# A change to a kernel

A Trainium2 kernel in raw Bass. Each change is traced through the code before it is run; then its result is given, and at the end why.

## The inputs

From the reference program:

~~~python
D_MODEL = 1024
BATCH = 1
SEQ = 512
DEPTH = 1
CHUNK = 64
N_LEFT_CHUNKS = 8
BAND = (N_LEFT_CHUNKS + 1) * CHUNK
A_HEADS = 8
A_HEAD_DIM = 64
A_WIDTH = A_HEADS * A_HEAD_DIM
REL_CLIP = 256
B_HEADS = 8
B_HEAD_DIM = 64
B_WIDTH = B_HEADS * B_HEAD_DIM
IDX_HEADS = 8
IDX_DIM = 32
TOPK_MAX = 256
Q_BLOCK = 128
ROPE_THETA = 500000.0
ROT_DIM_B = B_HEAD_DIM // 4
ROT_DIM_IDX = IDX_DIM // 4
EPS = 1e-6
NEG = -1e30
SPLIT_SIZES = (
    A_WIDTH, A_WIDTH, A_WIDTH, A_WIDTH,
    B_WIDTH, B_HEAD_DIM, B_HEAD_DIM, B_WIDTH,
    IDX_HEADS * IDX_DIM, IDX_DIM, IDX_HEADS,
    D_MODEL, D_MODEL,
)
IN_WIDTH = sum(SPLIT_SIZES)
DEPTH_2 = 2
N_MIXERS = 2
N_A_LAYERS = (DEPTH_2 + 1) // 2
N_B_LAYERS = DEPTH_2 // 2
HG_HEADS = 6
HG_KDIM = 128
HG_VDIM = 128
HG_CHUNK = 64
HG_F = HG_HEADS * HG_KDIM
HG_V = HG_HEADS * HG_VDIM
MLA_HEADS = 6
MLA_Q_LORA = 384
MLA_KV_LORA = 256
MLA_NOPE = 128
MLA_ROPE = 64
MLA_QK = MLA_NOPE + MLA_ROPE
MLA_VDIM = 128
ROPE_THETA_2 = 10000.0
MIX_W = 768
def setup_inputs(seed=0):
    out = dict(first_inputs(seed))
    for name, value in second_inputs(seed + 1).items():
        if name != "x":
            out[name + "_2"] = value
    return out
def setup_inputs(seed=0):
    import zlib
    import numpy as np
    out = dict(_drawn_inputs(seed))
    spreads = {}
    factors = {'norm_gain': 3.452,
     'b_merge': 8.0,
     'rel_bias': 5.569,
     'mix_norm_g_2': 3.402,
     'ffn_norm_g_2': 2.84,
     'mem_norm_g_2': 8.0,
     'mem_q_norm_g_2': 8.0,
     'mem_k_norm_g_2': 8.0,
     'conv_b_2': 2.913,
     'hg_lb_logits_2': 2.902,
     'hg_out_norm_g_2': 4.622,
     'mla_qa_norm_g_2': 8.0,
     'mla_kva_norm_g_2': 8.0,
     'mla_q_norm_g_2': 8.0,
     'mla_k_norm_g_2': 8.0}
    for name, (base, spread) in spreads.items():
        noise = np.random.default_rng([zlib.crc32(name.encode()), seed]).standard_normal(out[name].shape)
        drawn = base * np.exp(spread * noise) if base else spread * noise
        out[name] = __import__('jax').numpy.asarray(drawn.astype(out[name].dtype))
    for name, factor in factors.items():
        out[name] = (out[name] * factor).astype(out[name].dtype)
    return out
~~~

## The kernel

This version passes the check below. Parts that the changes do not touch are left out, as marked.

~~~python
import itertools
from contextlib import ExitStack
import numpy as np
import concourse.bass as bass
from concourse import mybir
F32 = mybir.dt.float32
F32R = mybir.dt.float32r
I32 = mybir.dt.int32
I8 = mybir.dt.int8
ALU = mybir.AluOpType
ACT = mybir.ActivationFunctionType
P = 128
# ... lines 13 to 15 left out
KD = D // P
# ... lines 17 to 27 left out
HG = 6
LEVELS = [64, 32, 16, 8, 4, 2, 1]
MLH = 6
FF = 22
RING = 4
SPLIT = 2
# ... lines 34 to 43 left out
class Job:
    def __init__(self, slabs, banks, kts, empties):
        self.slabs, self.banks, self.kts, self.empties = slabs, banks, kts, empties
        self.done = slabs[-1] + 1
    def bank(self, t=0):
        return PLACE[self.banks[t]]
def plan_stream():
    jobs, emptied, place, before, n, u, at_ = {}, [], [], [], 0, 0, 0
    count = {"act": 0, "dve": 0}
    latest = {}
    def add(name, nslab, nbank, kts, who, among=(0, 1, 2, 3)):
        nonlocal n, u, at_
        jobs[name] = Job(list(range(n, n + nslab)), list(range(u, u + nbank)), kts, who)
        n += nslab
        for _ in range(nbank):
            count[who] += 1
            emptied.append((who, count[who]))
            b = among[at_ % len(among)]
            at_ = at_ % len(among) + 1
            place.append(b)
            before.append(latest.get(b))
            latest[b] = u
            u += 1
# ... lines 67 to 89 left out
    for k in range(HG):
        add(f"hf{k}", 1, 1, KD, "act")
    for k in range(HG):
        add(f"hq{k}", 1, 1, KD, "act")
    for k in range(2):
        add(f"hv{k}", 4, NT, KD, "act")
# ... lines 96 to 102 stand in the diff
            add(f"wo{l}{k}", 1, 1, KD, "dve")
        for k in range(FF):
            add(f"ua{l}_{k}", 1, 1, KD, "dve")
            add(f"ub{l}_{k}", 1, 1, KD, "dve")
        for k in range(KD):
            add(f"dn{l}{k}", 3, 1, FF, "dve")
    ffn(0)
    assert at_ % 4 == 0
# ... lines 111 to 127 left out
    return jobs, emptied, place, before, n
JOBS, EMPTIED, PLACE, BEFORE, NSLAB = plan_stream()
NSLAB = -(-(NSLAB + SPLIT) // RING) * RING
# ... lines 131 to 133 left out
def plan_heads():
    plan, idx, groups = {}, 0, {}
    for group, names, parts, m, nt in (("mk", [f"mk{l}{k}" for l in range(2) for k in range(2)], 1, 2, MEM // P),
                                       ("qm0", ["qm00", "qm01"], 1, 2, NT), ("ho", [f"ho{h}" for h in range(HG)], 1, 1, NT),
# ... lines 138 to 148 left out
HEADS, GROUPS = plan_heads()
# ... lines 150 to 155 left out
def build(nc, stream, xt_in, memt_in, pars, convp, consts, rope_tabs, toep, masks8, resets, cz_in, pos_in, out):
    with ExitStack() as ctx:
# ... lines 158 to 163 left out
        def sem(name):
            return ctx.enter_context(nc.semaphore(name))
# ... lines 166 to 182 left out
        TMP = at("TMP", [P, 2, TOK], 110)
# ... lines 184 to 216 left out
        YH = at("YH", [P, KD, TOK], A0 + 0, F32R)
        YL = at("YL", [P, KD, TOK], A0 + 16, F32R)
        HB = at("HB", [P, HG, TOK], A0 + 0)
        HKQ = at("HKQ", [P, 2 * HG, TOK], A0 + 20)
        HK, HQ = HKQ[:, 0:HG, :], HKQ[:, HG:2 * HG, :]
        HV = at("HV", [P, NT, HG * P], A0 + 44)
        HGT = at("HGT", [P, HG, TOK], A0 + 56)
# ... lines 224 to 256 left out
        DBS = ctx.enter_context(nc.psum_tensor("DB", [P, 4, TOK], F32))
        SC = [bank(f"SC{i}") for i in range(2)]
        TB = bank("TB")
        OB = bank("OB")
        DB = [DBS[:, i, :] for i in range(4)] + [TB[:, :]]
# ... lines 262 to 272 left out
        def col(name, i=0):
            c = COLS[name][0] + i
            return PAR[:, c:c + 1]
        raw_in = [sem(f"raw_in{i}") for i in range(RING)]
# ... lines 277 to 279 left out
        act_emptied = sem("act_emptied")
# ... lines 281 to 317 left out
        o_out = sem("o_out")
# ... lines 319 to 322 left out
        hs_std = sem("hs_std")
        hs_done = sem("hs_done")
# ... lines 325 to 339 left out
        ang_done = sem("ang_done")
        sin_done = sem("sin_done")
        sin_neg = sem("sin_neg")
        dve_chain = sem("dve_chain")
        act_chain = sem("act_chain")
        arena_free = sem("arena_free")
# ... lines 346 to 356 stand in the diff
        GROUP0 = {"a": 0, "b": 4, "m0": 8, "l": 10, "m1": 16}
        def flipped(s):
            if s["kind"][0] == "m":
                return DB[1].rearrange("p (e w) -> p e w", e=2), PT[:, 0, :].rearrange("p (e w) -> p e w", e=2)
            return DBS[:, 0:2, 0:s["w"]], PT[:, :, 0:s["w"]]
        def steps_a():
            for p in range(4):
                for i in range(NT):
                    for e in range(2):
# ... lines 366 to 368 left out
                        yield dict(qk=[(QA[r, p, P * i:P * i + P], KA[r, p, 0:w])], w=w,
# ... lines 370 to 373 left out
        def steps_b():
            for p in range(4):
                for i in range(NT):
                    for e in range(2):
# ... lines 378 to 380 left out
                        yield dict(qk=[(QB[r, p, P * i:P * i + P], KBT[r, 0:w])], w=w,
# ... lines 382 to 385 left out
        def steps_m(l):
            q = QM if l == 0 else QM1
            for p in range(2):
                for i in range(NT):
                    for e in range(2):
                        r = slice(DH * e, DH * e + DH)
                        h = 2 * p + e
                        yield dict(qk=[(q[r, p, P * i:P * i + P], MKT[l][r, p, :])], w=MEM,
# ... lines 394 to 397 left out
        def steps_l():
            for j in range(0, MLH, 2):
                for i in range(NT):
                    for e in range(2):
                        h, r = j + e, HALF[e]
                        w = P * (i + 1)
                        yield dict(qk=[(QN[:, h, P * i:P * i + P], KN[:, h, 0:w]),
# ... lines 405 to 409 left out
        segments, g = {}, 0
        for name, it in (("ab", list(steps_a()) + list(steps_b())), ("m0", list(steps_m(0))),
                         ("l", list(steps_l())), ("m1", list(steps_m(1)))):
            for s in it:
                s["g"], s["group"] = g, GROUP0[s["kind"]] + s["grp"]
                s["score"] = SCORE[name][g % len(SCORE[name])]
                s["scored"] = g - g % 2 + 2 - len(SCORE[name])
                g += 1
            two, first_group = name in ("ab", "l"), it[0]["group"]
            for s in it:
                s["left"] = s["group"] - (two and s["group"] > first_group)
            segments[name] = list(zip(it[0::2], it[1::2]))
        block = ctx.enter_context(nc.Block())
        @block.sync
        def _(sp):
            for k in range(0, KD, 2):
                sp.dma_start(X[:, k, :], xt_in[k]).then_inc(x_in[k], 16)
            for j in range(RING):
# ... lines 428 to 432 left out
            with sp.Fori(1, NSLAB // RING) as it:
                for j in range(RING):
                    sp.wait_ge(lo_done, it * RING + (j - RING + 1))
                    sp.dma_start(RAW[:, j, :], stream[bass.ds(it * RING + j, 1)].rearrange("o p n -> (o p) n")
                                 ).then_inc(raw_in[j], 16)
            for m in range(KD):
                sp.wait_ge(dve_emptied, EMPTIED[JOBS[f"dn1{m}"].banks[0]][1])
# ... lines 440 to 442 left out
        def _(pool):
            def low(j, n):
                s = j % SPLIT
                pool.wait_ge(hi_done, n + 1)
                nc.gpsimd.tensor_tensor(WL[:, s, :], RAW[:, j, :], WH[:, s, :].bitcast(F32),
                                        ALU.subtract).then_inc(lo_done, 1)
            def lows(first, end):
                a, b = -(-first // RING), end // RING
                for n in range(first, a * RING):
                    low(n % RING, n)
                with pool.Fori(a, b) as it:
                    for j in range(RING):
                        low(j, it * RING + j)
                for n in range(b * RING, end):
                    low(n % RING, n)
# ... lines 458 to 464 stand in the diff
                for l in range(8):
                    e = SB[:, l % 2, :]
                    if l >= 2:
                        pool.wait_ge(lv_x, 9 * h + l - 1)
                    elif h:
                        pool.wait_ge(lv_x, 9 * h - 2 * (l == 0))
                    if l < 7:
                        m = LEVELS[l]
                        bv = b.rearrange("p (n s m) -> p n s m", s=2, m=m)
                        ev = e.rearrange("p (n s m) -> p n s m", s=2, m=m)
                        ref = bv[:, :, 0, m - 1:m].broadcast_to([P, TOK // (2 * m), m])
                        nc.gpsimd.tensor_tensor(ev[:, :, 1, :], bv[:, :, 1, :], ref, ALU.subtract)
                        nc.gpsimd.tensor_tensor(ev[:, :, 0, :], ref, bv[:, :, 0, :], ALU.subtract).then_inc(lv_e, 1)
                    else:
# ... lines 479 to 489 stand in the diff
            mm = nc.tensor.matmul
            def wait_empty(u):
                if BEFORE[u] is not None:
                    who, c = EMPTIED[BEFORE[u]]
                    pe.wait_ge(act_emptied if who == "act" else dve_emptied, c)
            def feature_job(*args, **kw):
                for _ in feature_tiles(*args, **kw):
                    pass
            def feature_tiles(name, hi, lo, n=TOK, xready=None, inputs=None):
                job = JOBS[name]
                u = job.banks[0]
                wait_empty(u)
                o = DB[job.bank()][:, 0:n]
                for k in range(job.kts):
                    sl = job.slabs[k // 8]
                    s, c = sl % SPLIT, slice(P * (k % 8), P * (k % 8) + P)
                    if k % 8 == 0:
                        pe.wait_ge(lo_done, sl + 1)
                    if xready is not None:
                        pe.wait_ge(xl_done, xready + k + 1)
                    if inputs is not None:
                        pe.wait_ge(*inputs(k))
                    mm(o, WH[:, s, c], hi(k), start=(k == 0), stop=False)
                    mm(o, WH[:, s, c], lo(k), start=False, stop=False)
                    last = mm(o, WL[:, s, c], hi(k), start=False, stop=(k == job.kts - 1))
                    if k % 8 == 7 or k == job.kts - 1:
                        last.then_inc(slab_used, 1)
                    yield
            def packed_job(name, operands):
                for _ in packed_tiles(name, operands):
                    pass
            def packed_tiles(name, operands):
                job = JOBS[name]
                sl = job.slabs[0]
                s = sl % SPLIT
                pe.wait_ge(lo_done, sl + 1)
                for a, (hi, lo) in enumerate(operands):
                    wait_empty(job.banks[a])
                    o = DB[job.bank(a)][:, :]
# ... lines 529 to 536 left out
                    yield
# ... lines 538 to 540 left out
            def token_tiles(name, hi, lo, n, tiles=NT, xready=None):
                job = JOBS[name]
                per = job.kts // len(job.slabs)
                for j, sl in enumerate(job.slabs):
                    pe.wait_ge(lo_done, sl + 1)
                    s = sl % SPLIT
                    for kk in range(per):
# ... lines 548 to 550 left out
                        for t in range(tiles):
                            if k == 0:
                                wait_empty(job.banks[t])
# ... lines 554 to 561 left out
            def xh(k):
                return XH[:, k, :]
            def xl(k):
# ... lines 565 to 576 left out
            def norm_sum(q, n=TOK):
                pe.wait_ge(acc_done, ACC[q] + (KD - 1 if q in SQB else 1))
                sum_cols(SC[0], PB[:, 0 if q in SQB else 2, 0:n], ONES[:, 0:1]).then_inc(ss_done, 1)
            def norm_spread(q, n=TOK):
                pe.wait_ge(rs_ready, q + 1)
                spread(SC[1], RS[:, 0:n]).then_inc(rs_spread, 1)
            def attention(seg, banks_read, beside=None, pieces=1):
                n = len(seg)
                for wait in banks_read:
                    pe.wait_ge(*wait)
                for k in range(n + 3):
                    if k < n:
                        pair = seg[k]
                        if pair[0]["scored"] > 0:
                            pe.wait_ge(bm_done, pair[0]["scored"])
                        for a in range(len(pair[0]["qk"])):
                            for s in pair:
                                last = mm(s["score"][:, 0:s["w"]], *s["qk"][a], start=(a == 0), stop=(a == len(s["qk"]) - 1))
                                if a == len(s["qk"]) - 1:
                                    last.then_inc(qk_done, 1)
                    for _ in range(pieces if beside is not None and k >= 2 else 0):
                        next(beside, None)
                    if k >= 3:
                        pair = seg[k - 3]
                        pe.wait_ge(pt_done, pair[0]["g"] // 2 + 1)
                        if pair[0]["first"] and pair[1]["left"]:
                            pe.wait_ge(o_out, pair[1]["left"])
                        nv = len(pair[0]["v"])
                        _, pt = flipped(pair[0])
                        for t in range(nv):
                            for e, s in enumerate(pair):
                                last = mm(s["o"], s["v"][t], pt[:, e, P * t:P * t + P], start=(t == 0), stop=(t == nv - 1))
                        last.then_inc(pv_done, 1)
                    if 2 <= k < n + 2:
                        pair = seg[k - 2]
                        if pair[0]["g"]:
                            pe.wait_ge(pt_done, pair[0]["g"] // 2)
                        tb, _ = flipped(pair[0])
                        for e, s in enumerate(pair):
                            pe.wait_ge(nrm_done, s["g"] + 1)
                            for t in range(s["w"] // P):
                                last = nc.tensor.transpose(tb[:, e, P * t:P * t + P], PROB[s["g"] % 4][:, P * t:P * t + P], IDENT)
                        last.then_inc(tr_done, 1)
# ... lines 620 to 624 left out
            def emptied(name):
                return act_emptied, EMPTIED[JOBS[name].banks[-1]][1]
# ... lines 627 to 641 left out
            def head_spread(name, bank_=None):
                q = HEADS[name][0]
                pe.wait_ge(hs_bc, q + 1)
                if q >= 2 and name[:2] != "ho":
                    pe.wait_ge(hs_done, q - 1)
# ... lines 647 to 649 left out
                spread(bank_ if bank_ is not None else (SC[1], OB)[q % 2], src[:, 0:n]).then_inc(hs_rb, 1)
# ... lines 651 to 655 left out
            pe.wait_ge(*emptied("vbiw"))
# ... lines 657 to 670 left out
            fill = ["qa2", "qa3", "ka0", "ka1", "ka2", "ka3"]
# ... lines 672 to 683 left out
            for g in ("qb", "ga", "gb"):
                for k in range(4):
                    feature_job(f"{g}{k}", xh, xl)
                    if g == "gb":
                        rotate(4 + k, ROTB, QB[:, k, :], emptied(f"qb{k}"))
            pe.wait_ge(roped, 8)
            pe.wait_ge(irelu_done, n)
            pe.wait_ge(*emptied("va"))
            attention(segments["ab"], [emptied("gb3")], itertools.chain(*(feature_tiles(f"za{k}", xh, xl) for k in range(KD))), 2)
            assert JOBS["zb0"].bank() != 3
            for k in range(KD):
                feature_job(f"zb{k}", xh, xl)
                if k == 0:
                    pe.wait_ge(o_out, 8)
# ... lines 698 to 722 left out
            for k in range(HG):
                feature_job(f"hf{k}", xh, xl, xready=XLB[3] if k == 0 else None)
                if k == 1:
                    for a in range(4):
                        head_sum("mk", a)
                if k == 2:
                    for a in range(4):
                        head_spread(f"mk{a // 2}{a % 2}")
            for k in range(HG):
# ... lines 732 to 738 stand in the diff
                for l in range(10):
                    if h == 1 and l in (0, 1):
                        head_sum("qm0", l)
                    elif h >= 2 and l == 2:
                        head_sum("ho", h - 2)
                    if n >= 2:
                        pe.wait_ge(lv_cp, n - 1)
                    o = SC[n % 2]
                    pe.wait_ge(lv_w, n + 1)
                    for t in range(NT):
# ... lines 749 to 752 left out
                        elif l == 7:
                            last = mm(o[:, c], HK[:, h, c], HQ[:, h, c], start=True, stop=True)
                    if l == 8:
                        for a, (j, i) in enumerate(((0, 1), (1, 2), (2, 3))):
                            mm(o[:, P * a:P * a + P], KX[:, P * j:P * j + P], QX[:, P * i:P * i + P], start=True, stop=True)
                        last = mm(o[:, 3 * P:4 * P], KX2[:, 0, :], QX[:, 2 * P:3 * P], start=True, stop=True)
                    if l == 9:
                        mm(o[:, 0:P], KX2[:, 1, :], QX[:, 3 * P:4 * P], start=True, stop=True)
                        last = mm(o[:, P:2 * P], KX2[:, 2, :], QX[:, 3 * P:4 * P], start=True, stop=True)
# ... lines 762 to 768 stand in the diff
                            next(job, None)
                pe.wait_ge(lv_cp, n)
                if h:
                    pe.wait_ge(ho_out, h)
                slot = {(0, 1): 0, (1, 2): 1, (2, 3): 2, (0, 2): 3, (1, 3): 4, (0, 3): 5}
                for i in range(NT):
                    for j in range(i + 1):
# ... lines 776 to 794 stand in the diff
                pe.drain().then_inc(arena_free, 1)
                norm_sum(ni)
                norm_spread(ni)
                ja = JOBS[f"ua{l}_0"]
                s0, u0 = ja.slabs[0], ja.banks[0]
                d0 = EMPTIED[BEFORE[u0]][1]
                with pe.Fori(0, FF // 2) as it:
                    for j in range(4):
                        pe.wait_ge(dve_emptied, it * 4 + (d0 + j))
                        pe.wait_ge(lo_done, it * 4 + (s0 + j + 1))
                        s = (s0 + j) % SPLIT
                        for k in range(KD):
                            c = slice(P * k, P * k + P)
                            o = DB[j][:, :]
                            if j == 0:
                                pe.wait_ge(xl_done, XLB[ni] + k + 1)
                            mm(o, WH[:, s, c], xh(k), start=(k == 0), stop=False)
                            mm(o, WH[:, s, c], xl(k), start=False, stop=False)
                            last = mm(o, WL[:, s, c], xh(k), start=False, stop=(k == KD - 1))
                        last.then_inc(slab_used, 1)
                jd = JOBS[f"dn{l}0"]
                s0, u0 = jd.slabs[0], jd.banks[0]
                d0 = EMPTIED[BEFORE[u0]][1]
                with pe.Fori(0, KD // 4) as it:
                    for j in range(4):
                        pe.wait_ge(dve_emptied, it * 4 + (d0 + j))
                        o = DB[j][:, :]
                        for k in range(FF):
                            sl = s0 + 3 * j + k // 8
                            s, c = sl % SPLIT, slice(P * (k % 8), P * (k % 8) + P)
                            if k % 8 == 0:
                                pe.wait_ge(lo_done, it * 12 + (sl + 1))
                            if j == 0:
                                pe.wait_ge(g_done, FF * l + k + 1)
                            mm(o, WH[:, s, c], GH[:, k, :], start=(k == 0), stop=False)
                            mm(o, WH[:, s, c], GL[:, k, :], start=False, stop=False)
                            last = mm(o, WL[:, s, c], GH[:, k, :], start=False, stop=(k == FF - 1))
                            if k % 8 == 7 or k == FF - 1:
# ... lines 833 to 839 stand in the diff
                feature_job(f"cq{k}", xh, xl, xready=XLB[5] if k == 0 else None)
            for k in range(2):
                feature_job(f"ckv{k}", xh, xl)
            feature_job("kpe", xh, xl)
            for k in range(3):
                head_sum("cq", 0, k)
            feature_job("qm10", xh, xl)
# ... lines 847 to 849 left out
            feature_job("qm11", xh, xl)
            head_spread("ckv")
            cq, ckv = (lambda j: CQH[:, j, :], lambda j: CQL[:, j, :]), (lambda j: CKH[:, j, :], lambda j: CKL[:, j, :])
            pe.wait_ge(hs_done, HEADS["cq"][0] + 1)
# ... lines 854 to 872 left out
            pe.wait_ge(hs_done, HEADS["ckv"][0] + 1)
            ukn0, ukn1 = packed_tiles("ukn0", [ckv] * 4), packed_tiles("ukn1", [ckv] * 2)
            uv0, uv1 = token_tiles("uv0", *ckv, 384), token_tiles("uv1", *ckv, 384)
            def turn(k):
                rotate(9 + k, ROTM, QR[:, k, :], (hs_done, HEADS[f"qn{2 * k + 1}"][0] + 1))
# ... lines 878 to 880 left out
            next(ukn0)
            head_sum("qn", 4, 1)
            for _ in ukn0:
                pass
            pe.wait_ge(hs_std, HEADS["qn5"][0] + 1)
            pe.wait_ge(kpe_sq, 1)
            sum_cols(SC[0][:, 72:76], PB[:, 2, :], BONES[:, 0:1]).then_inc(kpe_ss, 1)
# ... lines 888 to 911 left out
            pe.wait_ge(hs_done, HEADS["kn5"][0] + 1)
# ... lines 913 to 916 left out
        def _(act):
            A = nc.scalar.activation
            split_next = [0]
            def high(n, turn=0, turns=0):
                if n >= SPLIT:
                    act.wait_ge(slab_used, turn * turns + (n - SPLIT + 1))
                act.wait_ge(raw_in[n % RING], turn * (16 * turns // RING) + 16 * (n // RING + 1))
                A(WH[:, n % SPLIT, :], RAW[:, n % RING, :], ACT.Copy).then_inc(hi_done, 1)
# ... lines 925 to 928 left out
            def job_ready(name):
                split_past(name)
                act.wait_ge(slab_used, JOBS[name].done)
            def evac(name, dst, func=ACT.Copy, t=0, width=TOK, **kw):
                job_ready(name)
                A(dst, DB[JOBS[name].bank(t)][:, 0:width], func, **kw).then_inc(act_emptied, 1)
            def norm_squares(ni, src, ready, n=TOK, tiles=range(KD)):
                for k in tiles:
# ... lines 937 to 939 left out
                    A(SQ[:, k % 2, 0:n] if k else PB[:, 0, 0:n], src(k), ACT.Square).then_inc(sq_done, 1)
            def norm_std(ni, n=TOK):
# ... lines 942 to 944 left out
                A(NR[:, 0:n // P, 0], SC[0][:, 0:n // P], ACT.Sqrt, scale=1.0 / D, bias=col("eps")).then_inc(std_done, 1)
            def norm_high(ni, n=TOK, halves=None):
                for l, base in halves or ((0, XTB[ni]),):
                    for k in range(KD):
# ... lines 949 to 951 left out
                        A(XH[:, k, n * l:n * l + n], TMP[:, k % 2, 0:n], ACT.Copy).then_inc(xh_done, 1)
# ... lines 953 to 955 left out
            def head_square(idx, src, n=TOK):
# ... lines 957 to 962 left out
                A(square_at(idx)[:, 0:n], src, ACT.Square).then_inc(hs_sq, 1)
            def group_std(group, scale, eps):
                g, names, m, nt = GROUPS[group]
                act.wait_ge(hs_ss, HEADS[names[-1]][1][-1] + 1)
                if group == "kn":
                    act.wait_ge(kn_sum, 1)
                if g >= 2:
                    act.wait_ge(hs_bc, HEADS[list(GROUPS.values())[g - 1][1][0]][0])
                bank_, c = SUMS_AT[group]
                n = m * nt * len(names)
                A(HR[:, g % 2, 0:n, 0], HR[:, g % 2, 0:n, 0] if group == "kn" else bank_[:, c:c + n], ACT.Sqrt, scale=scale,
                  bias=col("eps", eps)).then_inc(hs_std, len(names))
            def attention(seg, after=None):
                n = len(seg)
                for k in range(n + 1):
                    if k < n:
                        for s in seg[k]:
                            g = s["g"]
                            act.wait_ge(bm_done, g + 1)
                            if g >= 4:
                                act.wait_ge(tr_done, g // 2 - 1)
                            A(PROB[g % 4][:, 0:s["w"]], SHIFT[g % 4][:, 0:s["w"]], ACT.Exp, scale=-1.0,
                              bias=ST[:, g % 4:g % 4 + 1], accum_out=ST[:, 8 + g % 4:9 + g % 4]).then_inc(exp_done, 1)
                            if after is not None:
                                after(s)
                    if k >= 1:
                        s = seg[k - 1][0]
                        act.wait_ge(tr_done, s["g"] // 2 + 1)
                        if s["g"]:
                            act.wait_ge(pv_done, s["g"] // 2)
                        tb, pt = flipped(s)
                        A(pt, tb, ACT.Copy).then_inc(pt_done, 1)
# ... lines 995 to 1005 left out
            A(LBC[:, 0:18], LBC[:, 0:18], ACT.Exp).then_inc(lb_e, 1)
            job_ready("vbiw")
            A(SQ[0:72, 1, :], DB[JOBS["vbiw"].bank()][0:72, :], ACT.Copy).then_inc(act_emptied, 1)
# ... lines 1009 to 1012 left out
            A(VB[:, :, :], turned[:, :, 0:DH], ACT.Copy).then_inc(vb_turned, 1)
# ... lines 1014 to 1019 left out
            for i in range(1, NT):
                w = P * (i + 1)
                for h in range(IDXH):
# ... lines 1023 to 1025 left out
                    A(RELU[n % 4][:, 0:w], LOGIT[n % 4][:, 0:w], ACT.Relu).then_inc(irelu_done, 1)
# ... lines 1027 to 1042 left out
            def next_bias(s):
                done, at_ = divmod(s["g"] // 2 - 5, 4)
# ... lines 1045 to 1050 left out
            act.wait_ge(act_emptied, EMPTIED[JOBS["za7"].banks[0]][1])
            for k in range(KD):
                A(ZA[:, k, :], ZA[:, k, :], ACT.Sigmoid).then_inc(za_gate, 1)
# ... lines 1054 to 1090 left out
            for k in range(HG):
                if k == 1:
                    for a in range(4):
                        act.wait_ge(act_emptied, EMPTIED[JOBS["mv1"].banks[1]][1])
                        head_square(HEADS[f"mk{a // 2}{a % 2}"][1][0], MKT[a // 2][:, a % 2, :], MEM)
                    group_std("mk", 1.0 / DH, 0)
                job_ready(f"hf{k}")
                b = DB[JOBS[f"hf{k}"].bank()]
                A(HB[:, k, :], b[:, :], ACT.Sigmoid)
                A(HK[:, k, :], b[:, :], ACT.Sigmoid, scale=-1.0).then_inc(act_emptied, 1)
            act.wait_ge(lb_done, 1)
            for k in range(HG):
                act.wait_ge(act_emptied, EMPTIED[JOBS[f"hf{k}"].banks[0]][1])
                A(HB[:, k, :], HB[:, k, :], ACT.Ln, scale=LBC[:, 30 + k:31 + k], bias=LBC[:, 24 + k:25 + k]).then_inc(hf_ln, 1)
            for k in range(HG):
                evac(f"hq{k}", HQ[:, k, :], ACT.Silu)
            for k in range(2):
                for t in range(NT):
                    evac(f"hv{k}", HV[:, t, 384 * k:384 * k + 384], t=t, width=384)
            sq0 = HEADS["qm00"][1][0]
            def head_out(h):
                act.wait_ge(ho_mm, h + 1)
                A(HQ[:, h, :], OB[:, :], ACT.Copy).then_inc(ho_out, 1)
                act.wait_ge(ho_out, h + 1)
                square(h + 2, HQ[:, h, :])
            def square(use, src):
                if use >= 2:
                    act.wait_ge(hs_ss, sq0 + use - 1)
                A(TMP[:, use % 2, :], src, ACT.Square).then_inc(hs_sq, 1)
            act.wait_ge(act_emptied, EMPTIED[JOBS["hv1"].banks[-1]][1])
            for h in range(HG):
                for l in range(7):
# ... lines 1123 to 1127 left out
                    A(EX[l % 2][:, :], SB[:, l % 2, :], ACT.Exp).then_inc(lv_x, 1)
# ... lines 1129 to 1131 left out
                A(SQ[:, h % 2, :], HB[:, h, :], ACT.Exp).then_inc(lv_x, 1)
                act.wait_ge(lv_w, 10 * h + 6)
                A(EX[1][:, :], SB[:, 1, :], ACT.Exp).then_inc(lv_x, 1)
                if h == 0:
                    for k in range(2):
                        evac(f"qm0{k}", QM[:, k, :])
                    act.wait_ge(act_emptied, EMPTIED[JOBS["qm01"].banks[0]][1])
# ... lines 1139 to 1157 stand in the diff
                ja = JOBS[f"ua{l}_0"]
                s0, u0, base = ja.slabs[0], ja.banks[0], FF * l
                with act.Fori(0, FF // 2) as it:
                    for jj in range(2):
                        act.wait_ge(cv_g, it * 2 + (base + 2 * l + jj + 1))
                        for e, dst in ((0, SB), (1, PB)):
                            j = 2 * jj + e
                            w = CW[:, l, bass.ds(it * 2 + jj, 1), :].rearrange("p o c -> p (o c)")
                            high(s0 + j + SPLIT, it, 4)
                            act.wait_ge(slab_used, it * 4 + (s0 + j + 1))
                            A(dst[:, jj, :], DB[j][:, :], ACT.Identity, scale=w[:, 4 * e + 2:4 * e + 3],
                              bias=w[:, 4 * e + 3:4 * e + 4]).then_inc(cv_i, 1)
                        act.wait_ge(dve_emptied, it * 4 + (EMPTIED[u0 + 2 * jj][1]))
                        A(PT[:, jj, :], SB[:, jj, :], ACT.Silu).then_inc(cv_s, 1)
                s0 = JOBS[f"dn{l}0"].slabs[0]
                with act.Fori(0, KD // 4) as it:
                    for j in range(12):
                        high(s0 + j + SPLIT, it, 12)
                split_next[0] = s0 + 3 * KD + SPLIT
# ... lines 1177 to 1180 left out
            for k in range(3):
                evac(f"cq{k}", CQ[:, k, :])
            for k in range(2):
                evac(f"ckv{k}", CKV[:, k, :])
            act.wait_ge(act_emptied, EMPTIED[JOBS["ckv1"].banks[0]][1])
            for k in range(3):
                head_square(HEADS["cq"][1][k], CQ[:, k, :])
            group_std("cq", 1.0 / 384, 0)
            evac("kpe", KPE[:, :])
            for k in range(2):
                head_square(HEADS["ckv"][1][k], CKV[:, k, :])
            evac("qm10", QM1[:, 0, :])
            group_std("ckv", 1.0 / 256, 0)
            evac("qm11", QM1[:, 1, :])
            act.wait_ge(act_emptied, EMPTIED[JOBS["qm11"].banks[0]][1])
            for k in range(2):
                head_square(HEADS[f"qm1{k}"][1][0], QM1[:, k, :])
            group_std("qm1", 1.0, 1)
            for k, t in enumerate((SINM, COSM)):
                act.wait_ge(ang_done, k + 1)
                A(t[:, :], PB[:, 2 * k, :], ACT.Sin).then_inc(sin_done, 1)
            act.wait_ge(sin_done, 2)
            def evacuated(name, t=0):
                act.wait_ge(act_emptied, EMPTIED[JOBS[name].banks[t]][1])
# ... lines 1205 to 1214 left out
            A(PB[:, 2, :], KPE[:, :], ACT.Square).then_inc(kpe_sq, 1)
# ... lines 1216 to 1234 left out
        def _(dve):
            V = nc.vector
            chain = [0]
            def link(ins):
                chain[0] += 1
                ins.then_inc(dve_chain, 1)
                dve.wait_ge(dve_chain, chain[0])
# ... lines 1242 to 1252 left out
            def norm(ni, srcs, halfway=None):
# ... lines 1254 to 1261 left out
                for a in range(len(srcs) + 1):
                    if a == KD and halfway is not None:
                        halfway()
                    if a < len(srcs):
                        src, gain, _ = srcs[a]
                        if base + a >= 2:
                            dve.wait_ge(xl_done, base + a - 1)
                        V.scalar_tensor_tensor(TMP[:, a % 2, 0:n], src, gain, SC[1][:, 0:n], ALU.mult, ALU.mult).then_inc(xt_done, 1)
                    if a:
                        src, _, (k, c) = srcs[a - 1]
                        dve.wait_ge(xh_done, base + a)
                        V.tensor_tensor(XL[:, k, c], TMP[:, (a - 1) % 2, 0:n], XH[:, k, c].bitcast(F32),
                                        ALU.subtract).then_inc(xl_done, 1)
# ... lines 1275 to 1283 left out
            def rope(r, x, cos, sin):
# ... lines 1285 to 1289 left out
                V.tensor_tensor(x, x, TMP[:, 0, :], ALU.add).then_inc(roped, 1)
            def add_to_x(name, k):
                j = JOBS[name]
                dve.wait_ge(slab_used, j.done)
                V.tensor_tensor(X[:, k, :], X[:, k, :], DB[j.bank()][:, :], ALU.add).then_inc(dve_emptied, 1)
                dve.wait_ge(dve_emptied, EMPTIED[j.banks[0]][1])
# ... lines 1296 to 1300 left out
            def group_roots(group):
                g, names, m, nt = GROUPS[group]
                dve.wait_ge(hs_std, HEADS[names[-1]][0] + 1)
# ... lines 1304 to 1322 left out
            def group_out(s):
# ... lines 1324 to 1335 left out
                V.tensor_tensor(lo[:, t, :], src, hi[:, t, :].bitcast(F32), ALU.subtract).then_inc(o_out, 1)
                if src is not s["bank"]:
                    dve.wait_ge(o_out, s["group"] + 1)
            def attention(seg, beside=None):
                n, leaving = len(seg), []
                def normalise(pair):
                    for s in pair:
                        g = s["g"]
                        dve.wait_ge(exp_done, g + 1)
                        V.reciprocal(ST[:, 16 + g % 4:17 + g % 4], ST[:, 8 + g % 4:9 + g % 4]).then_inc(sums_done, 1)
                    for s in pair:
                        g, p = s["g"], PROB[s["g"] % 4][:, 0:s["w"]]
                        dve.wait_ge(sums_done, g + 1)
                        V.tensor_scalar(p, p, ST[:, 16 + g % 4:17 + g % 4], None, ALU.mult).then_inc(nrm_done, 1)
                for k in range(n + 4):
                    for _ in range(4 if beside is not None and k >= 2 else 0):
                        next(beside, None)
                    if 2 <= k < n + 2:
                        normalise(seg[k - 2])
                    if k < n:
                        for s in seg[k]:
                            g = s["g"]
                            if s["kind"] == "a" and s["first"]:
                                dve.wait_ge(toep_in[s["grp"] % 2], 16 * (1 + s["grp"] // 2))
                            dve.wait_ge(qk_done, g + 1)
                            if g >= 4:
                                dve.wait_ge(exp_done, g - 3)
                            V.tensor_tensor_reduce(out=SHIFT[g % 4][:, 0:s["w"]], in0=s["score"][:, 0:s["w"]], in1=s["bias"],
                                                   scale=-1.0, scalar=3.0e38, op0=ALU.add, op1=ALU.min,
                                                   accum_out=ST[:, g % 4:g % 4 + 1]).then_inc(bm_done, 1)
                    if k >= 4:
                        leaving += [group_out(s) for s in seg[k - 4] if s["last"]]
                    while leaving and seg[0][0]["kind"][0] == "m" and next(leaving[0], "left") != "left":
                        pass
                    for _ in range(6 if seg[0][0]["kind"] == "l" else 2):
                        if leaving and next(leaving[0], "left") == "left":
                            leaving.pop(0)
                for group in leaving:
                    for _ in group:
                        pass
                dve.wait_ge(tr_done, seg[-1][0]["g"] // 2 + 1)
# ... lines 1377 to 1384 left out
            V.tensor_tensor(LBC[:, 12:18], lg[2], mx, ALU.subtract).then_inc(lb_e, 1)
# ... lines 1386 to 1425 left out
            dve.wait_ge(o_out, 8)
            for k in range(KD):
                j = JOBS[f"pab{k}"]
                dve.wait_ge(slab_used, j.done)
                dve.wait_ge(za_gate, k + 1)
                V.tensor_tensor(TMP[:, 0, :], DB[j.bank()][:, :], ZA[:, k, :], ALU.mult).then_inc(dve_emptied, 1)
                dve.wait_ge(act_emptied, EMPTIED[JOBS[f"zb{k}"].banks[0]][1])
                V.tensor_tensor(TMP[:, 1, :], DB[j.bank(1)][:, :], SQ[:, k % 2, :], ALU.mult).then_inc(dve_emptied, 1)
                dve.wait_ge(dve_emptied, EMPTIED[j.banks[1]][1])
# ... lines 1435 to 1445 left out
            for k in range(KD):
                V.scalar_tensor_tensor(X[:, k, :], X[:, k, :], col("final_gain", k), SC[1][:, :], ALU.mult, ALU.mult).then_inc(x_new, 1)
# ... lines 1448 to 1454 left out
            for l in range(2):
                for k in range(2):
# ... lines 1457 to 1459 left out
                    V.scalar_tensor_tensor(MKT[l][:, k, :], MKT[l][:, k, :], col(f"mk{l}"), r, ALU.mult, ALU.mult).then_inc(hs_done, 1)
# ... lines 1461 to 1469 left out
            dve.wait_ge(act_emptied, EMPTIED[JOBS["hq5"].banks[0]][1])
            def query_norm(k):
                r = EX[k][:, :]
                dve.wait_ge(hs_rb, HEADS[f"qm0{k}"][0] + 1)
                V.scalar_tensor_tensor(QM[:, k, :], QM[:, k, :], col("mq0"), r, ALU.mult, ALU.mult).then_inc(hs_done, 1)
            for h in range(HG):
# ... lines 1476 to 1502 left out
                def place(l):
# ... lines 1504 to 1511 left out
                    s = SC[n % 2]
# ... lines 1513 to 1524 left out
                        V.tensor_copy(AX[:, a:b_, :].rearrange("p t n -> p (t n)"), s[:, 0:P * (b_ - a)]).then_inc(lv_cp, 1)
                for t in range(10):
                    if 1 <= t <= 8:
                        weigh(t - 1)
                    if t >= 2:
                        place(t - 2)
# ... lines 1531 to 1537 stand in the diff
                    yield
# ... lines 1539 to 1556 stand in the diff
                dve.wait_ge(arena_free, {0: 3, 1: 6}[l])
                x_norm(ni, gain)
                ja = JOBS[f"ua{l}_0"]
                u0, base, c0 = ja.banks[0], FF * l, chain[0]
                d0 = EMPTIED[u0][1]
                V.drain().then_inc(cv_g, 2)
                with dve.Fori(0, FF // 2) as it:
                    for jj in range(2):
                        pair = it * 2 + (base + jj)
                        for e, dst in ((0, SB), (1, PB)):
                            j = 2 * jj + e
                            y, u = dst[:, jj, :], DB[j]
# ... lines 1569 to 1577 left out
                        V.tensor_tensor(TMP[:, jj, :], PT[:, jj, :], PB[:, jj, :], ALU.mult).then_inc(cv_g, 1)
# ... lines 1579 to 1581 left out
                        V.tensor_copy(gh, TMP[:, jj, :]).then_inc(dve_chain, 1)
                        dve.wait_ge(dve_chain, it * 6 + (c0 + 3 * jj + 3))
                        V.tensor_tensor(gl, TMP[:, jj, :], gh.bitcast(F32), ALU.subtract).then_inc(g_done, 1)
                chain[0] = c0 + 6 * (FF // 2)
                jd = JOBS[f"dn{l}0"]
                s0, u0, c1 = jd.slabs[0], jd.banks[0], chain[0] + 1
                link(V.memset(PB[:, 2, :], 0.0))
                with dve.Fori(0, KD // 4) as it:
                    for j in range(4):
                        dve.wait_ge(slab_used, it * 12 + (s0 + 3 * j + 3))
                        x = X[:, bass.ds(it * 4 + j, 1), :].rearrange("p o n -> p (o n)")
                        V.tensor_tensor(x, x, DB[j][:, :], ALU.add).then_inc(dve_emptied, 1)
                        if l == 0:
                            dve.wait_ge(dve_emptied, it * 4 + EMPTIED[u0 + j][1])
# ... lines 1596 to 1599 left out
                if l == 0:
                    chain[0] += 2 * KD
# ... lines 1602 to 1623 left out
            dve.wait_ge(hs_done, HEADS["cq"][0] + 1)
# ... lines 1625 to 1630 left out
            dve.wait_ge(hs_done, HEADS["ckv"][0] + 1)
            dve.wait_ge(act_emptied, EMPTIED[JOBS["kpe"].banks[0]][1])
            V.tensor_scalar(KPR[:, :], KPE[:, :], col("kn", 1), None, ALU.mult).then_inc(gain_done, 1)
# ... lines 1634 to 1636 left out
            for k in range(2):
                r = head_root(f"qm1{k}")
                V.scalar_tensor_tensor(QM1[:, k, :], QM1[:, k, :], col("mq1"), r, ALU.mult, ALU.mult).then_inc(hs_done, 1)
# ... lines 1640 to 1644 left out
            for h in range(MLH):
# ... lines 1646 to 1649 left out
                V.scalar_tensor_tensor(QR[half, h // 2, :], QR[half, h // 2, :], col("qn", 1)[half], r[half], ALU.mult,
                                       ALU.mult).then_inc(hs_done, 1)
                if h == 4:
                    dve.wait_ge(kpe_ss, 1)
                    dve.wait_ge(hs_ss, HEADS["kn5"][1][0] + 1)
# ... lines 1655 to 1664 left out
            for h in range(MLH):
# ... lines 1666 to 1669 left out
                V.tensor_tensor(KR[half, h // 2, :], KPR[half, :], r[half], ALU.mult).then_inc(hs_done, 1)
# ... lines 1671 to 1673 left out
def host_layout(inputs):
# ... lines 1675 to 1690 left out
    def token(name, w):
        t, slabs = tiles(w), JOBS[name].slabs
# ... lines 1693 to 1821 left out
~~~

## The check

Each version is built for the chip and then run in the instruction-level simulator with its race detector on. The run must end, and the outputs must be finite and agree with the reference within bounds. A version can fail by a data race, a semaphore race, a deadlock, NaN or inf, wrong values, a read of memory that it has not written, or a refusal by the build. The simulator fills memory that was never written with NaN and refuses most reads of bytes that still belong to an earlier tile.

## Change 1, to the kernel above

~~~diff
--- before.py
+++ after.py
@@ -96,7 +96,7 @@
     for k in range(2):
         add(f"qm0{k}", 1, 1, KD, "act", (0, 1))
     for k in range(HG):
-        add(f"hg{k}", 1, 1, KD, "act", (0, 1))
+        add(f"hg{k}", 1, 1, KD, "act", (0, 4))
     at_ = 0
     def ffn(l):
         for k in range(KD):
@@ -346,11 +346,12 @@
         gain_done = sem("gain_done")
         cv_g = sem("cv_g")
         hg_silu = sem("hg_silu")
+        yh_done = sem("yh_done")
         reset_ready = sem("reset_ready")
         out_done = sem("out_done")
         OUT2 = (OB, DB[3])
         EX = (DB[2], DB[3])
-        SCORE = {"ab": (SC[0], SC[1]), "m0": (SC[0], SC[1], TB, DB[0]),
+        SCORE = {"ab": (SC[0], SC[1]), "m0": (SC[0], SC[1]),
                  "l": (SC[0], SC[1], TB, DB[2]), "m1": (SC[0], SC[1], TB, DB[0])}
         SHIFT = (SB[:, 0, :], SB[:, 1, :], SQ[:, 0, :], SQ[:, 1, :])
         PROB = (PB[:, 0, :], PB[:, 1, :], PB[:, 2, :], RS[:, :])
@@ -458,7 +459,6 @@
             s0 = JOBS["qm00"].slabs[0]
             lows(0, JOBS["za7"].done + SPLIT)
             lows(JOBS["za7"].done + SPLIT, s0 + 2)
-            slabs = [[], [2, 3], [4, 5], [6], [7], [8]]
             pool.wait_ge(decays_ready, 1)
             for h in range(HG):
                 b = HB[:, h, :]
@@ -479,11 +479,10 @@
                         bv = b.rearrange("p (n m) -> p n m", m=P)
                         nc.gpsimd.tensor_tensor(e.rearrange("p (n m) -> p n m", m=P),
                                                 bv[:, :, P - 1:P].broadcast_to([P, NT, P]), bv, ALU.subtract).then_inc(lv_e, 1)
-                    if l == 1:
-                        for n in slabs[h]:
-                            low((s0 + n) % RING, s0 + n)
-            low((s0 + 9) % RING, s0 + 9)
-            lows(s0 + 10, JOBS["uv1"].done + SPLIT)
+                    if h == 1 and l == 1:
+                        low((s0 + 2) % RING, s0 + 2)
+                        low((s0 + 3) % RING, s0 + 3)
+            lows(s0 + 4, JOBS["uv1"].done + SPLIT)
             lows(JOBS["uv1"].done + SPLIT, NSLAB)
         @block.tensor
         def _(pe):
@@ -732,7 +731,6 @@
                 feature_job(f"hq{k}", xh, xl)
             for k in range(2):
                 token_job(f"hv{k}", xh, xl, 384)
-            fill = ["qm00", "qm01"] + [f"hg{k}" for k in range(HG)]
             n = 0
             pe.wait_ge(*emptied("hv1"))
             for h in range(HG):
@@ -762,7 +760,7 @@
                     last.then_inc(lv_mm, 1)
                     n += 1
                     if l == 0:
-                        beside = [feature_tiles(fill.pop(0), xh, xl) for _ in range(2 if h < 2 else 1)]
+                        beside = [feature_tiles(f"qm0{k}", xh, xl) for k in range(2 if h == 0 else 0)]
                     for job in beside if l < 8 else ():
                         next(job)
                         if l == 7:
@@ -776,19 +774,26 @@
                         a = PT[:, h % 2, P * i:P * i + P] if j == i else AX[:, slot[j, i], :]
                         last = mm(OB[:, P * i:P * i + P], HV[:, j, P * h:P * h + P], a, start=(j == 0), stop=(j == i))
                 last.then_inc(ho_mm, 1)
-            assert not fill
             def head_spreads():
                 for h in range(HG):
                     if h >= 2:
                         pe.wait_ge(hs_done, HEADS[f"ho{h - 2}"][0] + 1)
                     head_spread(f"ho{h}", DB[2 + h % 2])
                     yield
+            def gates_and_spreads():
+                gates = itertools.chain(*(feature_tiles(f"hg{k}", xh, xl) for k in range(HG)))
+                spreads = head_spreads()
+                for k in range(len(segments["m0"])):
+                    for _ in range(6):
+                        next(gates, None)
+                    next(spreads, None)
+                    yield
             for k in range(2):
                 head_spread(f"qm0{k}", EX[k])
             head_sum("ho", HG - 2)
             head_sum("ho", HG - 1)
             pe.wait_ge(hs_done, HEADS["qm01"][0] + 1)
-            attention(segments["m0"], [emptied("hg5"), (hs_std, HEADS["ho5"][0] + 1)], head_spreads())
+            attention(segments["m0"], [(hs_std, HEADS["ho5"][0] + 1)], gates_and_spreads())
             def tail(l, hi, lo, ni, inputs):
                 for k in range(KD):
                     feature_job(f"wo{l}{k}", hi, lo, inputs=inputs if k == 0 else None)
@@ -833,7 +838,7 @@
                                 last.then_inc(slab_used, 1)
                 pe.drain().then_inc(arena_free, 1)
             tail(0, lambda j: YH[:, j, :], lambda j: YL[:, j, :], 4,
-                 lambda j: (hs_done, HEADS["ho5"][0] + 1) if j < HG else (o_out, j + 3))
+                 lambda j: (yh_done, j + 1) if j < HG else (o_out, j + 3))
             norm_sum(5)
             norm_spread(5)
             for k in range(3):
@@ -1139,19 +1144,25 @@
                     for k in range(2):
                         square(k, QM[:, k, :])
                 else:
-                    for k in ((0, 1), (2,), (3,), (4,), (5,))[h - 1]:
-                        evac(f"hg{k}", HGT[:, k, :])
-                if h:
                     head_out(h - 1)
                 if h == 4:
-                    act.wait_ge(act_emptied, EMPTIED[JOBS["hg4"].banks[0]][1])
-                    A(HGT[:, 0:5, :], HGT[:, 0:5, :], ACT.Silu).then_inc(hg_silu, 1)
                     group_std("qm0", 1.0, 1)
             head_out(HG - 1)
-            act.wait_ge(act_emptied, EMPTIED[JOBS["hg5"].banks[0]][1])
-            A(HGT[:, 5, :], HGT[:, 5, :], ACT.Silu).then_inc(hg_silu, 1)
             group_std("ho", 1.0 / P, 0)
-            attention(segments["m0"])
+            def gate_out(s):
+                k = s["g"] // 2 - segments["m0"][0][0]["g"] // 2
+                for j in range(4):
+                    if s["g"] % 2 and k == 2 + (8 * j + 7) // 6:
+                        evac(f"hg{j}", HGT[:, j, :])
+                        if j == 3:
+                            gates_done(0, 4)
+            def gates_done(a, b):
+                act.wait_ge(act_emptied, EMPTIED[JOBS[f"hg{b - 1}"].banks[0]][1])
+                A(HGT[:, a:b, :], HGT[:, a:b, :], ACT.Silu).then_inc(hg_silu, 1)
+            attention(segments["m0"], gate_out)
+            for j in (4, 5):
+                evac(f"hg{j}", HGT[:, j, :])
+            gates_done(4, 6)
             def tail(l, ni):
                 split_past(f"wo{l}{KD - 1}")
                 norm_rest(ni)
@@ -1531,7 +1542,6 @@
                 place(8)
                 place(9)
             def head_outputs():
-                dve.wait_ge(hg_silu, 2)
                 group_roots("ho")
                 for h in range(HG):
                     head_copy("ho", h, HB[:, h, :])
@@ -1539,18 +1549,25 @@
                 for h in range(HG):
                     dve.wait_ge(hs_rb, HEADS[f"ho{h}"][0] + 1)
                     r = DB[2 + h % 2][:, :]
-                    link(V.scalar_tensor_tensor(TMP[:, 0, :], HQ[:, h, :], col("onorm"), r, ALU.mult, ALU.mult))
-                    yield
-                    link(V.tensor_tensor(TMP[:, 1, :], TMP[:, 0, :], HGT[:, h, :], ALU.mult))
+                    V.scalar_tensor_tensor(HQ[:, h, :], HQ[:, h, :], col("onorm"), r, ALU.mult, ALU.mult).then_inc(hs_done, 1)
+                    for _ in range(4):
+                        yield
+                dve.wait_ge(hs_done, HEADS["ho5"][0] + 1)
+                for h in range(HG):
+                    dve.wait_ge(hg_silu, 1 if h < 4 else 2)
+                    link(V.tensor_tensor(TMP[:, 1, :], HQ[:, h, :], HGT[:, h, :], ALU.mult))
                     yield
                     link(V.tensor_copy(YH[:, h, :], TMP[:, 1, :]))
                     yield
-                    V.tensor_tensor(YL[:, h, :], TMP[:, 1, :], YH[:, h, :].bitcast(F32), ALU.subtract).then_inc(hs_done, 1)
-                    dve.wait_ge(hs_done, HEADS[f"ho{h}"][0] + 1)
+                    V.tensor_tensor(YL[:, h, :], TMP[:, 1, :], YH[:, h, :].bitcast(F32), ALU.subtract).then_inc(yh_done, 1)
+                    dve.wait_ge(yh_done, h + 1)
                     yield
             for k in range(2):
                 query_norm(k)
-            attention(segments["m0"], head_outputs())
+            outputs = head_outputs()
+            attention(segments["m0"], outputs)
+            for _ in outputs:
+                pass
             def tail(l, ni, gain):
                 for k in range(KD):
                     add_to_x(f"wo{l}{k}", k)
~~~

### Trace

1. Hunks in order.
- Plan: `hg` jobs move from banks (0, 1) to (0, 4); `DB[4]` is `TB`.
- New semaphore `yh_done`; `SCORE["m0"]` shrinks to `SC[0], SC[1]`.
- Pool: slabs s0+2 and s0+3 lowered at h=1, l=1; the rest after the head loop.
- PE: only `qm0k` run beside head 0; `hg` runs inside `attention(segments["m0"])` with the spreads; the wait on `emptied("hg5")` goes; `wo0` waits on `yh_done`.
- ACT: `hg` evacuated through `gate_out` in the attention, `hg4`, `hg5` after it; Silu over 0:4 and 4:6.
- DVE: `HQ` scaled in place, incrementing `hs_done`; gate products later under `hg_silu`; the generator is drained after the attention.

2. Does the plan still count correctly? `add` counts "act" in the order qm00, qm01, hg0..hg5, and ACT evacuates in that order (h=0, then pairs 3, 4, 5, 7, then 4, 5). The `hg` jobs alternate between two banks, so `hg2` waits for `hg0`, `hg3` for `hg1`, and so on. `at_ = 0` follows, so `wo00` is again in bank 0. `DB` has five entries, so `DB[4]` indexes.

3. PE piece counts. `segments["m0"]` has 2·4·2 = 16 steps, 8 pairs. `gates_and_spreads` yields 8 times with 6 tiles each: 48 = 6 jobs × 8 tiles. It is called at k=2..10, 9 times; the ninth returns None. Tiles by k: k=2 hg0 0–5; k=3 hg0 6,7 and hg1 0–3; k=4 hg1 4–7, hg2 0,1; k=5 hg2 2–7; k=6 hg3 0–5; k=7 hg3 6,7, hg4 0–3; k=8 hg4 4–7, hg5 0,1; k=9 hg5 2–7. Spreads ho0..ho5 fall at k=2..7.

4. ACT evacuation trips: `k == 2 + (8 * j + 7) // 6` gives 3, 4, 5, 7 for j=0..3, each on the odd step after its exp. hg0 ends at PE k=3, hg1 at 4, hg2 at 5, hg3 at 7. Each evacuation therefore waits for a job that PE ends in the same k, before that k's `pv` and transposes.

5. Can PE wait for ACT while ACT waits for PE? Exp of pair k needs `tr_done` for pair k-2, done at the end of PE's k. hg2 starts at PE k=4 and needs hg0 emptied at ACT k=3, which needs PE k=3 finished: earlier. hg3 at k=6 needs ACT k=4. hg4 at k=7 needs ACT k=5. hg5 at k=8 needs ACT k=7: exp of pair 7 needs the transpose of pair 5 (PE k=7) and `bm` of pair 7 (DVE k=7). ACT k=6 copies pair 5 after PE k=7. No cycle.

6. Slabs. The body of `split_past` is left out; `lows(..., done + SPLIT)` and `split_next[0] = s0 + 3 * KD + SPLIT` both agree with it running SPLIT slabs past a job. Evacuating qm00 and qm01 then raises s0+2 and s0+3 in head 0, exactly the two lowered at h=1, l=1. hg0's evacuation raises s0+4, whose `slab_used` wait s0+3 is hg0 itself. hg5 is slab s0+7, raised at hg3's evacuation (ACT k=7), needed at PE k=8. Pool is past its head loop by then, in `lows(s0 + 4, ...)`. Its slots stay n % RING and n % SPLIT. Closed.

7. DVE against PE. `head_outputs` has 6 copies, 6·4 scaling yields and 6·3 gate yields. At four per k from k=2: copies 0–3 at k=2, copies 4, 5 and scale 0 at k=3, scale h at k=3+h, to scale 5 at k=8. Scale h needs spread h, PE k=2+h. Spread h≥2 needs `hs_done` of ho(h-2), scaled at DVE k=h+1, one earlier than PE k=h+2. `hs_done` now marks exactly the read of `DB[2 + h % 2]` that this wait protects.

8. Does DVE block on `hg_silu`? The first gate product is item 30, at k=9. `hg_silu` 1 comes at ACT k=7, which needs `bm` of pair 7 from DVE k=7. h=3 starts at item 39, k=11. h=4 waits for `hg_silu` 2 only in the drain after the attention; ACT reaches it after pair 7's copy, which needs PE k=9 and DVE k=9. Normalising pair 7 comes after item 31 in DVE k=9, both of which need only `hg_silu` 1. Closed.

9. Two score banks. `scored` becomes g - g % 2, so pair k's scores wait for `bm` of pair k-1. DVE issues that at k-1, and its items there need spread k-2 at most, so it is met. Next segment: "l" starts at g=80 on `SC[0]`, `SC[1]` with `scored` 78, while g=78, 79 now used the same banks. Is this a collision? PE must first pass `tail(0)`, whose `wo00` waits `o_out` 10 for j=7; DVE raises that after its reads of g=78, 79. Ordered.

10. Bank 1 after the dropped wait. `flipped` writes `DB[1]`; its latest earlier users are qm01 and the hv evacuations. PE still waits `hs_std` for ho5, which ACT raises after waiting `act_emptied` for qm01. Bank `TB`: no m0 score, transpose or spread uses it now; earlier readers precede the same wait or `BEFORE`. The m0 output bank is in omitted lines, but the spread schedule k=2..7 in `DB[2]`, `DB[3]` is unchanged.

11. After m0: `wo01` writes `DB[1]`, but `wo00` already waited `o_out` 10, behind the last `pv` and so behind `pt_done`. `wo02`, `wo03` follow `yh_done` 6, which is behind the scaling reads. hg5's bank is read by ACT before `hg_silu` 2, hence before `yh_done` 5. PSUM collisions, which the Trainium skill (PSUM) says are per bank and quadrant, are excluded here.

12. SBUF aliases. `YH` [0, 16) covers `HB` [0, 12): row h is overwritten after `hs_done` ho5, after every spread. `YL` [16, 32) reaches `HK` only; `HQ` starts at 32, so in-place scaling is not clobbered. ACT's square of `HQ` ends before `hs_std`. `HGT` [56, 68) was live in m0 before too.

13. `XH` and `XL` are now read through m0. Their placement is left out. The m0 writers shown include `YH`/`YL` over the arena where `HB` and `HK` already coexisted with live `XH`, plus `SB`, `SQ`, `PB`, `RS`, `PT`, `TMP`, used in or before the heads. The next `XH` write is in norm 4, after ACT's `slab_used` wait for hg5.

14. Same-engine order. The Trainium skill (VectorE) warns that a read after a write on that engine needs a semaphore: `HQ` is read after `hs_done` ho5, `TMP[:, 1]` and `YH` after `link`, and the next `TMP` write after `yh_done`. ACT's Silu waits `act_emptied` of hg3, then hg5. `chain[0]` counts its own links, so 12 instead of 18 stays consistent.

15. No fault found. The riskiest access is hg5's start at PE k=8 in hg3's bank, closed by `wait_empty` against ACT's evacuation at pair 7, which depends on nothing later than PE k=7. The forecast is a pass; the residue is the omitted placement of `XH` and `XL`.

Verdict before the run: it passes the check (chance of passing: 86 in 100).

### Result

The version passed the check. It also gave the right result on a Trainium2 chip.

## Why change 1 passed

A near version deadlocked:

~~~text
DeadlockException: Deadlock detected!
simulate(): machine quiescent with 6 timeline(s) still parked — deadlock:
  Core 0: ACT waits for PE, PE waits for ACT.
  The program has branches, so an instruction said to be still to come may never run.
  Core 0: ACT is stuck at I-8024 (EventSemaphore, just before kernel.py:929): slab_used (Sem106) is 96 and must be >= 97. PE I-4366 (Matmult, kernel.py:513) would add 1, but comes 24 instructions after I-4335, where PE is stuck; 64 more instructions would add to it.
[cut]
~~~

From that version to this one:

~~~diff
--- before.py
+++ after.py
@@ -785,5 +785,5 @@
                 spreads = head_spreads()
                 for k in range(len(segments["m0"])):
-                    for _ in range(5):
+                    for _ in range(6):
                         next(gates, None)
                     next(spreads, None)
@@ -1152,11 +1152,16 @@
             def gate_out(s):
                 k = s["g"] // 2 - segments["m0"][0][0]["g"] // 2
-                for j in range(HG):
-                    if s["g"] % 2 and k == 2 + (8 * j + 7) // 5:
+                for j in range(4):
+                    if s["g"] % 2 and k == 2 + (8 * j + 7) // 6:
                         evac(f"hg{j}", HGT[:, j, :])
-                if s["g"] % 2 and k == 3 + (8 * HG - 1) // 5:
-                    act.wait_ge(act_emptied, EMPTIED[JOBS["hg5"].banks[0]][1])
-                    A(HGT[:, :, :], HGT[:, :, :], ACT.Silu).then_inc(hg_silu, 1)
+                        if j == 3:
+                            gates_done(0, 4)
+            def gates_done(a, b):
+                act.wait_ge(act_emptied, EMPTIED[JOBS[f"hg{b - 1}"].banks[0]][1])
+                A(HGT[:, a:b, :], HGT[:, a:b, :], ACT.Silu).then_inc(hg_silu, 1)
             attention(segments["m0"], gate_out)
+            for j in (4, 5):
+                evac(f"hg{j}", HGT[:, j, :])
+            gates_done(4, 6)
             def tail(l, ni):
                 split_past(f"wo{l}{KD - 1}")
@@ -1548,9 +1553,7 @@
                     for _ in range(4):
                         yield
-                for _ in range(16):
-                    yield
-                dve.wait_ge(hg_silu, 1)
                 dve.wait_ge(hs_done, HEADS["ho5"][0] + 1)
                 for h in range(HG):
+                    dve.wait_ge(hg_silu, 1 if h < 4 else 2)
                     link(V.tensor_tensor(TMP[:, 1, :], HQ[:, h, :], HGT[:, h, :], ALU.mult))
                     yield
~~~

The riskiest place is where the six gate jobs share two banks while ACT empties them, wholly or in part, from inside the attention. `attention` calls `after(s)` only while `k < n`, so `gate_out` sees pairs 0 to 7. With `range(6)`, eight steps issue 48 tiles, all six jobs, and `2 + (8 * j + 7) // 6` gives 3, 4, 5, 7 for `hg0` to `hg3`. `for j in (4, 5)` empties the last two after the attention. PE starts `hg5` at its k=8, after `hg3` is emptied at pair 7.

In the near version `range(5)` issues 40 tiles, so `hg5` never runs. `2 + (8 * j + 7) // 5` gives 3, 5, 6, 8, 9, 11, and the Silu test asks for k=12, so `hg3`, `hg4`, `hg5` and the Silu are never reached. ACT falls through to `split_past` in `tail`, where a later slab needs the `slab_used` that `hg5` would have given: 96, must be 97. PE likely stands at `wo00`'s `wait_empty`, which needs `hg4` emptied. The message fits: the missing increment is 24 instructions on, and one eight-tile job is 24 matmuls. The part printed does not show PE's own wait. The deciding rule comes from the code: every job must be issued and emptied by calls that really occur.

The trace in hindsight. The forecast was right. Steps 3, 4 and 5 decided it: 8 steps of 6 tiles make 48, the evacuations fall at k=3, 4, 5, 7, and `hg4`, `hg5` are emptied after the loop. Step 8 settled the `hg_silu` waits: the first product is item 30 at k=9, h=3 starts at item 39, and 40 items run before the drain.



Step 6 rested on `split_past`, whose body is left out, and step 13 on the left-out placement of `XH` and `XL`. Step 10 left the m0 output bank to omitted lines. The pass settles those doubts for the simulator, and the chip run gave the right result.

To carry over. When jobs are spread over the steps of a software-pipelined loop, multiply pieces by steps and compare with the total work, and check that each step number at which a consumer fires lies inside the range in which its callback is called. Work left over needs its own lines after the loop, on each engine, producing or emptying, that has it left over.
